# A change to a kernel

A Trainium2 kernel in Tile. Each change is traced through the code before it is run; then its result is given, and at the end why.

## The inputs

From the reference program:

~~~python
D_MODEL = 1024
BATCH = 1
SEQ = 512
DEPTH = 2
CHUNK = 64
N_MEM = 256
D_MIX = D_MODEL
D_A = D_MIX // 2
D_B = D_MIX - D_A
HGRN_KDIM = 128
HGRN_HEADS = D_A // HGRN_KDIM
HGRN_VDIM = D_A // HGRN_HEADS
POOL_WINDOWS = (2, 4, 8, 16)
POOL_GROUPS = len(POOL_WINDOWS)
POOL_CH = D_B // POOL_GROUPS
D_IN = 4 * D_A + D_B
D_FF = ((8 * D_MODEL // 3) + 127) // 128 * 128
XA_HEADS = 4
XA_HEAD_DIM = D_MODEL // XA_HEADS
EPS = 1e-6
kernel_name = 'hymba_hgrn2_pool_macaron_memxattn'
_drawn_inputs = setup_inputs
def setup_inputs(seed: int = 0) -> dict:
    key = jax.random.key(seed)
    ks = jax.random.split(key, 24)
    f32 = jnp.float32
    def nrm(k, shape, scale):
        return jax.random.normal(k, shape, f32) * scale
    def gain(k, shape):
        return 1.0 + 0.1 * jax.random.normal(k, shape, f32)
    L, D, F = DEPTH, D_MODEL, D_FF
    return {
        'x': nrm(ks[0], (BATCH, SEQ, D), 1.0),
        'mem': nrm(ks[1], (BATCH, N_MEM, D), 1.0),
        'ffn1_norm': gain(ks[2], (L, D)),
        'ffn1_w1': nrm(ks[3], (L, D, F), D ** -0.5),
        'ffn1_w3': nrm(ks[4], (L, D, F), D ** -0.5),
        'ffn1_w2': nrm(ks[5], (L, F, D), F ** -0.5),
        'mix_norm': gain(ks[6], (L, D)),
        'w_in': nrm(ks[7], (L, D, D_IN), D ** -0.5),
        'lb_logits': nrm(ks[8], (L, D_A), 1.0),
        'hgrn_norm': gain(ks[9], (L, D_A)),
        'pool_w': nrm(ks[10], (L, POOL_GROUPS, POOL_CH, POOL_CH), POOL_CH ** -0.5),
        'pool_scale': gain(ks[11], (L, D_B)),
        'w_out': nrm(ks[12], (L, D_MIX, D), D_MIX ** -0.5),
        'xa_norm': gain(ks[13], (L, D)),
        'mem_norm': gain(ks[14], (L, D)),
        'xa_wq': nrm(ks[15], (L, D, D), D ** -0.5),
        'xa_wkv': nrm(ks[16], (L, D, 2 * D), D ** -0.5),
        'xa_wo': nrm(ks[17], (L, D, D), D ** -0.5),
        'ffn2_norm': gain(ks[18], (L, D)),
        'ffn2_w1': nrm(ks[19], (L, D, F), D ** -0.5),
        'ffn2_w3': nrm(ks[20], (L, D, F), D ** -0.5),
        'ffn2_w2': nrm(ks[21], (L, F, D), F ** -0.5),
        'final_norm': gain(ks[22], (D,)),
    }
def setup_inputs(seed=0):
    import zlib
    import numpy as np
    out = dict(_drawn_inputs(seed))
    spreads = {}
    factors = {'xa_norm': 4.622, 'mem_norm': 3.164}
    for name, (base, spread) in spreads.items():
        noise = np.random.default_rng([zlib.crc32(name.encode()), seed]).standard_normal(out[name].shape)
        drawn = base * np.exp(spread * noise) if base else spread * noise
        out[name] = __import__('jax').numpy.asarray(drawn.astype(out[name].dtype))
    for name, factor in factors.items():
        out[name] = (out[name] * factor).astype(out[name].dtype)
    return out
~~~

## The kernel

This version passes the check below.

~~~python
from contextlib import ExitStack
import concourse.bass as bass
import concourse.tile as tile
from concourse import mybir
from concourse._compat import with_exitstack
F32 = mybir.dt.float32
F32R = mybir.dt.float32r
I32 = mybir.dt.int32
AF = mybir.ActivationFunctionType
ALU = mybir.AluOpType
AX = mybir.AxisListType
P = 128
D = 1024
T = 512
M = 256
L = 2
NK = D // P
NT = T // P
DA = 512
H = 4
FF = 2816
NJ = FF // P
EPS = 1e-6
XH = 4
XSCALE = 256.0 ** -0.5
SLOTS = 38
PLAIN = 6
PARTS = ((0, 8), (8, 16), (16, 22))
VECS = {"ffn1_norm": 8, "mix_norm": 8, "xa_norm": 8, "mem_norm": 8, "ffn2_norm": 8,
        "hgrn_norm": 4, "pool_scale": 4, "lb_logits": 4}
MASKS = (1, 2, 4, 8, 16, 32)
VROW = {}
NV = 0
for _name, _n in VECS.items():
    VROW[_name] = NV
    NV += L * _n
@with_exitstack
def trunk_kernel(ctx: ExitStack, tc: tile.TileContext, ap: dict, out: bass.AP):
    nc = tc.nc
    pe, act, dve, pool = nc.tensor, nc.scalar, nc.vector, nc.gpsimd
    const = ctx.enter_context(tc.tile_pool(name="const", bufs=1))
    sp = ctx.enter_context(tc.tile_pool(name="sp", bufs=SLOTS))
    tp = ctx.enter_context(tc.tile_pool(name="tp", bufs=2))
    sm = ctx.enter_context(tc.tile_pool(name="sm", bufs=3))
    pacc = ctx.enter_context(tc.tile_pool(name="pacc", bufs=4, space=bass.MemoryType.PSUM))
    pp = ctx.enter_context(tc.tile_pool(name="pp", bufs=4, space=bass.MemoryType.PSUM))
    def acc_tile():
        return pacc.tile([P, 512], F32, tag="acc", name="acc")
    def ps_tile():
        return pp.tile([P, 512], F32, tag="ps", name="ps")
    def h_pair():
        t = s_tile([P, 2, 512], F32R, "h")
        return t[:, 0], t[:, 1]
    def s_tile(shape, dt, name):
        return sp.tile(shape, dt, tag="s", name=name)
    def split(hi, lo, src, scale=None):
        if scale is None:
            act.copy(hi, src)
            dve.tensor_tensor(lo, src, hi.bitcast(F32), op=ALU.subtract)
        else:
            act.activation(hi, src, AF.Copy, scale=scale)
            dve.scalar_tensor_tensor(lo, src, scale, hi.bitcast(F32), op0=ALU.mult, op1=ALU.subtract)
    def mm3(o, a, b, start, stop, more=False):
        pe.matmul(o, a[0], b[0], start=start, stop=False, skip_group_check=more)
        pe.matmul(o, a[0], b[1], start=False, stop=False, skip_group_check=more)
        pe.matmul(o, a[1], b[0], start=False, stop=stop, skip_group_check=more)
    class Weights:
        SPLIT, LOAD = 3, 7
        def __init__(self):
            self.src, self.raw, self.hl, self.at, self.todo = [], {}, {}, 0, []
        def cols(self, w, c):
            self.src.append((w[c], NK, P))
        def block(self, w, c):
            self.src.append((w[c], w[c + 1]))
        def rows(self, w, k, n, lo, hi):
            self.src.append((w.rearrange("(k p) d -> p k d", p=P)[:, k:k + n, lo:hi], n, hi - lo))
        def project(self, w, nk, order=None):
            for half in range(2):
                for g in groups(nk, order):
                    self.rows(w, g[0], len(g), half * 512, (half + 1) * 512)
        def ahead(self, i, n):
            m = 0
            while i < len(self.src) and m < n:
                yield i
                m += 2 if len(self.src[i]) == 2 else 1
                i += 1
        def load(self, i):
            if i in self.raw or i in self.hl:
                return
            if len(self.src[i]) == 2:
                ts = []
                for src in self.src[i]:
                    t = s_tile([P, 1024], F32, "raw")
                    nc.sync.dma_start(t.rearrange("p (a b) -> p a b", b=P), src)
                    ts.append(t)
                self.raw[i] = ts
                return
            src, a, b = self.src[i]
            t = s_tile([P, 1024], F32, "raw")
            tv = t[:, :a * b].rearrange("p (a b) -> p a b", b=b)
            for c in range(0, a, a if i else a // 2):
                ce = c + (a if i else a // 2)
                nc.sync.dma_start(tv[:, c:ce], src[:, c:ce])
            self.raw[i] = t
        def cut(self, i):
            if i in self.hl:
                return
            self.load(i)
            raw = self.raw.pop(i)
            if len(self.src[i]) == 2:
                r1, r2 = raw
                halves = lambda t: (t[:, :512], t[:, 512:])
                a11, a12 = halves(r1)
                a21, a22 = halves(r2)
                pair = lambda: (s_tile([P, 1024], F32R, "whi"), s_tile([P, 1024], F32R, "wlo"))
                h0, l0 = pair()
                split(h0, l0, r1)
                yield
                s1 = s_tile([P, 1024], F32, "wsum")
                dve.tensor_tensor(s1[:, :512], a11, a21, op=ALU.add)
                dve.tensor_tensor(s1[:, 512:], a21, a22, op=ALU.add)
                yield
                h1, l1 = pair()
                split(h1, l1, s1)
                yield
                s2 = s_tile([P, 1024], F32, "wsum")
                dve.tensor_tensor(s2[:, :512], s1[:, 512:], a11, op=ALU.add)
                dve.tensor_tensor(s2[:, 512:], s2[:, :512], a12, op=ALU.add)
                yield
                h2, l2 = pair()
                split(h2, l2, s2)
                yield
                t = s_tile([P, 2, 512], F32R, "w22")
                split(t[:, 0], t[:, 1], a22)
                parts = [*zip(halves(h0) + halves(h1) + halves(h2), halves(l0) + halves(l1) + halves(l2)), (t[:, 0], t[:, 1])]
                self.hl[i] = dict(zip(("a11", "a12", "c1", "s1", "q", "f", "a22"),
                                      [tuple(x.rearrange("p (a b) -> p a b", b=P) for x in p) for p in parts]))
                yield
                return
            _, a, b = self.src[i]
            hi, lo = s_tile([P, 1024], F32R, "whi"), s_tile([P, 1024], F32R, "wlo")
            n = a * b
            step = n if i else n // 2
            for c in range(0, n, step):
                split(hi[:, c:c + step], lo[:, c:c + step], raw[:, c:c + step])
            self.hl[i] = tuple(t[:, :n].rearrange("p (a b) -> p a b", b=b) for t in (hi, lo))
            yield
        def step(self):
            while self.todo:
                if next(self.todo[0], self) is self:
                    self.todo.pop(0)
                else:
                    return
        def first(self):
            self.todo.append(self.cut(0))
            self.step()
        def next(self):
            i = self.at
            self.at += 1
            while self.todo:
                self.step()
            ahead = [*self.ahead(i, self.SPLIT)]
            if i + self.SPLIT == len(self.src) - 1:
                ahead.append(i + self.SPLIT)
            block = len(self.src[i]) == 2
            for j in ahead:
                if j not in self.hl:
                    self.todo.append(self.cut(j))
                    if not block or j == i:
                        while self.todo:
                            self.step()
            for j in self.ahead(i, self.LOAD):
                self.load(j)
            return self.hl.pop(i)
    def groups(nk, order=None):
        order = list(order or range(nk))
        return [order[i:i + 2] for i in range(0, nk, 2)]
    wts = Weights()
    MIX_OUT = [6, 7, 4, 5, 0, 1, 2, 3]
    POOL_ORDER = [3, 2, 1, 0]
    for l in range(L):
        for w1, w3, w2 in (("ffn1_w1", "ffn1_w3", "ffn1_w2"), ("ffn2_w1", "ffn2_w3", "ffn2_w2")):
            for lo, hi in PARTS:
                for j in range(lo, hi):
                    if j < PLAIN:
                        wts.cols(ap[w1][l], j)
                        wts.cols(ap[w3][l], j)
                    elif j % 2 == 0:
                        wts.block(ap[w1][l], j)
                        wts.block(ap[w3][l], j)
                if hi == NJ and w1 == "ffn2_w1" and l == L - 1:
                    for k in [*range(lo, hi)] * 2:
                        wts.rows(ap[w2][l], k, 1, 0, D)
                else:
                    wts.project(ap[w2][l][lo * P:hi * P, :], hi - lo)
            if w1 == "ffn1_w1":
                for c in (4, 5, 6, 7, 0, 1, 2, 3, 12, 13, 14, 15):
                    wts.cols(ap["w_in"][l], c)
                for k in range(0, NK, 2):
                    wts.rows(ap["w_in_v"][l], k, 2, 0, DA)
                for g in POOL_ORDER:
                    wts.cols(ap["w_in"][l], 16 + g)
                wts.project(ap["w_out"][l], NK, MIX_OUT)
                for c in range(NK):
                    wts.cols(ap["xa_wk"][l], c)
                for c in range(NK):
                    wts.cols(ap["xa_wq"][l], c)
                for k in range(NK):
                    wts.rows(ap["xa_wv"][l], k, 1, 0, D)
                wts.project(ap["xa_wo"][l], NK)
    xall = const.tile([P, NK, T], F32, name="xall")
    xT = [xall[:, d] for d in range(NK)]
    vec = const.tile([P, NV], F32, name="vec")
    nc.scalar.dma_start(vec, ap["vec"])
    wts.load(0)
    for c, ce in ((0, 1), (1, 2), (2, 4), (4, 6), (6, 8)):
        nc.sync.dma_start(xall[:, c:ce], ap["x"][:, c:ce])
        if c == 2:
            wts.load(1)
    fixed = const.tile([P, P + 16 + 64 * len(MASKS)], F32, name="fixed")
    nc.sync.dma_start(fixed, ap["fixed"])
    ident = fixed[:, :P]
    cnt = fixed[:, P:P + 16]
    masks = {}
    for i, m in enumerate(MASKS):
        masks[m] = fixed[:, P + 16 + 64 * i:P + 16 + 64 * (i + 1)].bitcast(I32)
    ones = const.tile([P, P], F32, name="ones")
    pool.memset(ones, 1.0)
    ones_r = const.tile([P, P], F32R, name="ones_r")
    act.copy(ones_r, ones)
    nhalf = const.tile([P, 4], F32, name="nhalf")
    pool.memset(nhalf, -0.5)
    def vcol(name, l, i):
        c = VROW[name] + VECS[name] * l + i
        return vec[:, c:c + 1]
    lbt = const.tile([P, L, H], F32, name="lbt")
    olb = const.tile([P, L, H], F32, name="olb")
    def lower_bounds():
        at = VROW["lb_logits"]
        lg = [vec[:, at + l * H:at + (l + 1) * H] for l in range(L)]
        lmx = sm.tile([P, H], F32, tag="lmx", name="lmx", bufs=1)
        le = sm.tile([P, L, H], F32, tag="le", name="le", bufs=1)
        lsum = sm.tile([P, H], F32, tag="lsum", name="lsum", bufs=1)
        dve.tensor_tensor(lmx, lg[0], lg[1], op=ALU.max)
        for l in range(L):
            dve.tensor_tensor(le[:, l], lg[l], lmx, op=ALU.subtract)
        act.activation(le, le, AF.Exp)
        dve.tensor_tensor(lsum, le[:, 0], le[:, 1], op=ALU.add)
        dve.reciprocal(lsum, lsum)
        for l in range(L):
            dve.tensor_tensor(le[:, l], le[:, l], lsum, op=ALU.mult)
        dve.tensor_tensor(lbt[:, 0], le[:, 0], le[:, 0], op=ALU.subtract)
        dve.tensor_tensor(lsum, le[:, 0], le[:, 1], op=ALU.add)
        dve.tensor_tensor(lbt[:, 1], lsum, le[:, 0], op=ALU.subtract)
        dve.tensor_scalar(olb, lbt, -1.0, 1.0, op0=ALU.mult, op1=ALU.add)
    memr = const.tile([P, M], F32, name="memr")
    def prepare_mem():
        mr = [s_tile([P, D], F32, "mraw") for _ in range(2)]
        for i in range(2):
            nc.sync.dma_start(mr[i], ap["mem"][i * P:(i + 1) * P, :])
        yield
        mss = sm.tile([P, 2], F32, tag="mss", name="mss", bufs=1)
        for i in range(2):
            junk = s_tile([P, D], F32, "mjunk")
            act.activation(junk, mr[i], AF.Square, accum_out=mss[:, i:i + 1])
        mrs = sm.tile([P, 2], F32, tag="mrs", name="mrs", bufs=1)
        dve.tensor_scalar(mss, mss, 1.0 / D, EPS, op0=ALU.mult, op1=ALU.add)
        pool.tensor_tensor(mrs, mss, nhalf[:, :2], op=ALU.pow)
        dg = diagonals(mrs, 2)
        yield
        pr = col_to_row(dg, 2)
        act.copy(memr, pr[:, :M])
    def col_rsqrt(sq, inv, tag, tile=acc_tile):
        ps = tile()
        for i in range(NT):
            pe.matmul(ps[:, i:i + 1], sq[:, i * P:(i + 1) * P], ones[:, 0:1], start=True, stop=True)
        v = sm.tile([P, NT], F32, tag="v", name="v")
        dve.tensor_scalar(v, ps[:, :NT], inv, EPS, op0=ALU.mult, op1=ALU.add)
        col = sm.tile([P, NT], F32, tag=tag, name=tag)
        pool.tensor_tensor(col, v, nhalf, op=ALU.pow)
        return col
    def diagonals(col, n=NT):
        dg = s_tile([P, 2, NT, P], F32R, "dg")
        hi = sm.tile([P, NT], F32R, tag="chi", name="chi")[:, :n]
        lo = sm.tile([P, NT], F32, tag="clo", name="clo")[:, :n]
        dve.tensor_copy(hi, col)
        dve.tensor_tensor(lo, col, hi.bitcast(F32), op=ALU.subtract)
        for i in range(n):
            dve.tensor_scalar(dg[:, 0, i], ident, hi[:, i:i + 1].bitcast(F32), None, op0=ALU.mult)
            dve.tensor_scalar(dg[:, 1, i], ident, lo[:, i:i + 1], None, op0=ALU.mult)
        return dg
    def col_to_row(dg, n=NT, tile=acc_tile):
        pr = tile()
        for c in range(2):
            pe.matmul(pr[:, :n * P], ones_r, dg[:, c, :n].rearrange("p a b -> p (a b)"), start=c == 0, stop=c == 1)
        return pr
    class Norm:
        def __init__(self, gain, l, row=True, late=2):
            self.gain, self.l, self.row, self.late = gain, l, row, late
            self.h = [None] * NK
            self.sq = None
            self.ticks = 0
            self.waiting = []
            self.r = self.col = None
        def add(self, d):
            self.part(d)
            self.square(d)
        def part(self, d):
            hi, lo = h_pair()
            split(hi, lo, xT[d], scale=vcol(self.gain, self.l, d))
            self.h[d] = (hi, lo)
        def square(self, d):
            s = tp.tile([P, T], F32, tag="sq", name="sq")
            act.activation(s, xT[d], AF.Square)
            if self.sq is None:
                self.sq = s
            else:
                a = tp.tile([P, T], F32, tag="sqa", name="sqa")
                pool.tensor_tensor(a, self.sq, s, op=ALU.add)
                self.sq = a
        def tick(self):
            self.ticks += 1
            if self.ticks == self.late:
                self.col = col_rsqrt(self.sq, 1.0 / D, "rcol")
                if self.row:
                    self.dg = diagonals(self.col)
            if self.ticks == self.late + 1 and self.row:
                pr = col_to_row(self.dg)
                self.r = tp.tile([P, T], F32, tag="rrow", name="rrow", bufs=1)
                act.copy(self.r, pr)
                for fn in self.waiting:
                    fn()
        def then(self, fn):
            if self.r is None:
                self.waiting.append(fn)
            else:
                fn()
    def project(nk, parts, f, after, order=None, tiles=(ps_tile, acc_tile), between=()):
        gs = groups(nk, order)
        between = list(between)
        late = []
        for half in range(2):
            accs = [tiles[half]() for _ in range(4)]
            for gi, g in enumerate(gs):
                whl = wts.next()
                n = len(g)
                last = gi == len(gs) - 1
                todo = [(c, e) for e in range(n) for c in range(4)]
                if last:
                    todo = [(c, e) for c in range(4) for e in range(n)]
                for c, e in todo:
                    a = (whl[0][:, e, c * P:(c + 1) * P], whl[1][:, e, c * P:(c + 1) * P])
                    mm3(accs[c], a, parts[g[e]], start=gi == 0 and e == 0, stop=last and e == n - 1)
                    if last and e == n - 1:
                        d = half * 4 + c
                        dve.scalar_tensor_tensor(xT[d], accs[c], f, xT[d], op0=ALU.mult, op1=ALU.add)
                        if half:
                            after(d)
                        else:
                            late.append(d)
                if between:
                    between.pop(0)()
                if half:
                    for d in late[:2]:
                        after(d)
                    late = late[2:]
    def col_matmul(ps, parts, n=T):
        whl = wts.next()
        for k in range(NK):
            mm3(ps[:, :n], (whl[0][:, k, :], whl[1][:, k, :]), parts[k], start=k == 0, stop=k == NK - 1)
    HT = T // 2
    class Pairs:
        def __init__(self, norm):
            self.norm = norm
            self.b = {f: tuple(s_tile([P, 4, HT], F32R, f"b{e}") for e in "hl")
                      for f in ("b11", "b21", "b22", "t1", "t2", "t3", "t4")}
            self.open = None
        def operands(self):
            n = self.norm
            top, low = ([s_tile([P, 2, T], F32, x) for _ in range(2)] for x in ("top", "low"))
            def scaled(ts, d0):
                for e in range(4):
                    dve.scalar_tensor_tensor(ts[e // 2][:, e % 2], xT[d0 + e], vcol(n.gain, n.l, d0 + e), n.r,
                                             op0=ALU.mult, op1=ALU.mult)
            def part(ts, half):
                return [t[:, :, half * HT:(half + 1) * HT] for t in ts]
            def cut(f, ts):
                hi, lo = self.b[f]
                if len(ts) == 1:
                    split(hi, lo, ts[0])
                else:
                    for i, t in enumerate(ts):
                        split(hi[:, 2 * i:2 * i + 2], lo[:, 2 * i:2 * i + 2], t)
            def sums(fn, a, b):
                t = s_tile([P, 4, HT], F32, "bsum")
                for i in range(2):
                    fn(t[:, 2 * i:2 * i + 2], a[i], b[i])
                return t
            def less(o, a, b):
                dve.tensor_tensor(o, a, b, op=ALU.subtract)
            def both(o, a, b):
                dve.scalar_tensor_tensor(o, a, -1.0, b, op0=ALU.mult, op1=ALU.subtract)
            two = lambda t: [t[:, 0:2], t[:, 2:4]]
            scaled(top, 0)
            b11, b12 = part(top, 0), part(top, 1)
            cut("b11", b11)
            t1 = sums(less, b11, b12)
            cut("t1", [t1])
            yield
            scaled(low, 4)
            b21, b22 = part(low, 0), part(low, 1)
            cut("b21", b21)
            t2 = sums(both, two(t1), b22)
            cut("t2", [t2])
            yield
            cut("b22", b22)
            cut("t3", [sums(less, b22, b12)])
            yield
            cut("t4", [sums(both, two(t2), b21)])
        def product(self, ps, a, b, start):
            a, b = self.w[a], self.b[b]
            for k in range(4):
                mm3(ps[:, :HT], (a[0][:, k], a[1][:, k]), (b[0][:, k], b[1][:, k]), start=start and k == 0, stop=k == 3,
                    more=not start)
        def keep(self, ps):
            t = tp.tile([P, HT], F32, tag="keep", name="keep", bufs=6)
            act.copy(t, ps[:, :HT])
            return t
        def block(self, out):
            w = wts.next()
            last, self.open = self.open, None
            self.w = w
            z, y, x = ps_tile(), acc_tile(), acc_tile()
            self.product(z, "a11", "b11", True)
            c1 = self.keep(z)
            wts.step()
            if last:
                last[0]()
            self.w = w
            self.product(y, "s1", "t1", True)
            p5 = self.keep(y)
            wts.step()
            self.product(x, "a12", "b21", True)
            out.add(0, 0, x, c1)
            wts.step()
            if last:
                last[1]()
            self.w = w
            self.product(z, "q", "t2", False)
            u = self.keep(z)
            wts.step()
            self.product(y, "f", "b22", False)
            out.add(0, 1, y, u)
            wts.step()
            def third():
                self.w = w
                self.product(z, "c1", "t3", False)
                out.add(1, 1, z, p5)
            def fourth():
                self.w = w
                self.product(z, "a22", "t4", False)
                out.done(z)
            self.open = third, fourth
        def close(self):
            for fn in self.open or ():
                fn()
            self.open = None
    class Gate:
        def __init__(self):
            self.t = [tp.tile([P, T], F32, tag="gate", name="gate", bufs=4) for _ in range(2)]
        def add(self, i, half, ps, t):
            o = self.t[i][:, half * HT:(half + 1) * HT]
            dve.tensor_tensor(o, ps[:, :HT], t, op=ALU.add)
            if half:
                o = self.t[0] if i == 0 else o
                act.activation(o, o, AF.Silu, scale=-1.0 if i else 1.0)
        def done(self, ps):
            act.activation(self.t[1][:, :HT], ps[:, :HT], AF.Silu, scale=-1.0)
    class Up:
        def __init__(self, gate, a):
            self.gate = gate
            self.a = a
            self.t = [tp.tile([P, T], F32, tag="up", name="up", bufs=3) for _ in range(2)]
        def add(self, i, half, ps, t):
            o = self.t[i][:, half * HT:(half + 1) * HT]
            dve.tensor_tensor(o, ps[:, :HT], t, op=ALU.add)
            if i:
                dve.scalar_tensor_tensor(o, o, -1.0, self.gate.t[1][:, HT:], op0=ALU.mult, op1=ALU.mult)
            elif half:
                dve.tensor_tensor(self.t[0], self.t[0], self.gate.t[0], op=ALU.mult)
                split(self.a[0][0], self.a[0][1], self.t[0])
        def done(self, ps):
            dve.scalar_tensor_tensor(self.t[1][:, :HT], ps[:, :HT], -1.0, self.gate.t[1][:, :HT], op0=ALU.mult, op1=ALU.mult)
            split(self.a[1][0], self.a[1][1], self.t[1])
    def ffn(norm, after, start=None, between=None):
        pairs = None
        for lo, hi in PARTS:
            a = []
            for j in range(lo, hi):
                if j >= PLAIN:
                    ahl = s_tile([P, 2, T], F32R, "ahl")
                    a.append((ahl[:, 0], ahl[:, 1]))
                    if j % 2:
                        gate = Gate()
                        pairs.block(gate)
                        pairs.block(Up(gate, a[-2:]))
                        if between:
                            next(between, None)
                    continue
                if start and j < 2:
                    if j == 0:
                        first = start(norm)
                    p1, p3 = first[2 * j:2 * j + 2]
                else:
                    p1, p3 = ps_tile(), None
                    col_matmul(p1, norm.h)
                norm.tick()
                t1 = tp.tile([P, T], F32, tag="gate", name="t1", bufs=4)
                def left(p1=p1, t1=t1):
                    dve.tensor_tensor(t1, p1, norm.r, op=ALU.mult)
                    act.activation(t1, t1, AF.Silu)
                norm.then(left)
                if p3 is None:
                    p3 = ps_tile()
                    col_matmul(p3, norm.h)
                norm.tick()
                t3 = tp.tile([P, T], F32, tag="up", name="t3", bufs=3)
                ahl = s_tile([P, 2, T], F32R, "ahl")
                def right(p3=p3, t1=t1, t3=t3, ahl=ahl):
                    dve.tensor_tensor(t3, p3, norm.r, op=ALU.mult)
                    pool.tensor_tensor(t3, t1, t3, op=ALU.mult)
                    split(ahl[:, 0], ahl[:, 1], t3)
                norm.then(right)
                a.append((ahl[:, 0], ahl[:, 1]))
                if between:
                    next(between, None)
                if j == 1:
                    pairs = Pairs(norm)
                    operands = pairs.operands()
                if j:
                    next(operands, None)
            for _ in operands:
                pass
            pairs.close()
            if hi == NJ and after is None:
                return a
            project(hi - lo, a, 0.5, after if hi == NJ else (lambda d: None), tiles=(acc_tile, ps_tile))
    def mix(l, norm, after):
        f = [s_tile([P, 2, T], F32, "f") for _ in range(2)]
        kg = [s_tile([P, 2, T], F32, "kg") for _ in range(2)]
        q = [s_tile([P, 2, T], F32, "q") for _ in range(2)]
        qf = [s_tile([P, 2, T], F32, "qf") for _ in range(2)]
        atd = [s_tile([P, 2, NT, P], F32, "atd") for _ in range(2)]
        pw = s_tile([P, 4, P], F32, "pw")
        nc.sync.dma_start(pw, ap["pool_w"][l])
        for h in range(H):
            ps = ps_tile()
            col_matmul(ps, norm.h)
            norm.tick()
            def forget(h=h, ps=ps):
                z = tp.tile([P, T], F32, tag="gate", name="z", bufs=4)
                sn = tp.tile([P, T], F32, tag="up", name="sn", bufs=3)
                dve.tensor_tensor(z, ps, norm.r, op=ALU.mult)
                act.activation(sn, z, AF.Sigmoid, scale=-1.0)
                act.activation(z, z, AF.Sigmoid)
                dve.tensor_scalar(f[h // 2][:, h % 2], z, olb[:, l, h:h + 1], lbt[:, l, h:h + 1], op0=ALU.mult, op1=ALU.add)
                dve.tensor_scalar(kg[h // 2][:, h % 2], sn, olb[:, l, h:h + 1], None, op0=ALU.mult)
            norm.then(forget)
        r = norm.r
        for h in range(H):
            ps = ps_tile()
            col_matmul(ps, norm.h)
            dve.tensor_tensor(q[h // 2][:, h % 2], ps, r, op=ALU.mult)
            pool.tensor_tensor(qf[h // 2][:, h % 2], q[h // 2][:, h % 2], f[h // 2][:, h % 2], op=ALU.mult)
        off = [None] * H
        def products(a, b):
            t = tp.tile([P, T], F32, tag="sq", name="qk")
            hl = s_tile([P, 2, T], F32R, "qkp")
            pool.tensor_tensor(t if len(a.shape) == 2 else t.rearrange("p (h n) -> p h n", h=2), a, b, op=ALU.mult)
            split(hl[:, 0], hl[:, 1], t)
            return hl
        def column_sums(ps, hl):
            for c in range(2):
                pe.matmul(ps, ones_r, hl[:, c], start=c == 0, stop=c == 1)
        def place(g, m, ps):
            for hh in range(2):
                o = atd[g][:, hh].rearrange("p i (b e j) -> p i b e j", e=2, j=m)
                src = ps[:, hh * 256:(hh + 1) * 256].rearrange("p (i b j) -> p i b j", i=NT, j=m)
                mk = masks[m].rearrange("p (b j) -> p b j", j=m)
                for i in range(NT):
                    dve.copy_predicated(o[:, i, :, 1, :], mk, src[:, i])
        def levels():
            tot = f
            odd = [qf[g].rearrange("p h (n e) -> p h n e", e=2)[:, :, :, 1] for g in range(2)]
            even = [kg[g].rearrange("p h (n e) -> p h n e", e=2)[:, :, :, 0] for g in range(2)]
            near = [[products(q[g][:, hh], kg[g][:, hh]) for hh in range(2)] + [products(odd[g], even[g])] for g in range(2)]
            yield
            for m in (1, 2, 4, 8, 16, 32, 64, 128, 256):
                nb = T // (2 * m)
                tots = [None, None]
                for g in range(2):
                    if m == 1:
                        for hh in range(2):
                            ps = ps_tile()
                            column_sums(ps, near[g][hh])
                            dve.tensor_tensor(atd[g][:, hh], ps.rearrange("p (i t) -> p i t", t=P),
                                              ident.rearrange("p (o t) -> p o t", o=1).broadcast_to([P, NT, P]), op=ALU.mult)
                            yield
                        ps = ps_tile()
                        column_sums(ps, near[g][2])
                        place(g, m, ps)
                    elif m <= 32:
                        ps = ps_tile()
                        for hh in range(2):
                            for i in range(NT):
                                sl = slice(i * P, (i + 1) * P)
                                rhs = qf[g][:, hh, sl].rearrange("p (b e j) -> p b e j", e=2, j=m)[:, :, 1, :]
                                o = ps[:, (hh * NT + i) * 64:(hh * NT + i + 1) * 64]
                                pe.matmul(o, kg[g][:, hh, sl], rhs, start=True, stop=True)
                        place(g, m, ps)
                    elif m == 64:
                        ps = ps_tile()
                        for hh in range(2):
                            for i in range(NT):
                                a = kg[g][:, hh, i * P:i * P + 64]
                                b = qf[g][:, hh, i * P + 64:(i + 1) * P]
                                pe.matmul(ps[0:64, (hh * NT + i) * 64:(hh * NT + i + 1) * 64], a, b, start=True, stop=True)
                        dve.tensor_copy(atd[g][0:64, :, :, 64:128].rearrange("p h i t -> p (h i) t"),
                                        ps[0:64, :].rearrange("p (x t) -> p x t", t=64))
                    elif m == 128:
                        ps = ps_tile()
                        for hh in range(2):
                            off[2 * g + hh] = s_tile([P, 768], F32, "off")
                            for e in range(2):
                                a = kg[g][:, hh, 2 * e * P:(2 * e + 1) * P]
                                b = qf[g][:, hh, (2 * e + 1) * P:(2 * e + 2) * P]
                                pe.matmul(ps[:, (hh * 2 + e) * P:(hh * 2 + e + 1) * P], a, b, start=True, stop=True)
                        for hh in range(2):
                            act.copy(off[2 * g + hh][:, 0:128], ps[:, hh * 256:hh * 256 + 128])
                            act.copy(off[2 * g + hh][:, 640:768], ps[:, hh * 256 + 128:hh * 256 + 256])
                    else:
                        for hh in range(2):
                            ps = ps_tile()
                            for e in range(2):
                                pe.matmul(ps[:, e * 256:(e + 1) * 256], kg[g][:, hh, e * P:(e + 1) * P],
                                          qf[g][:, hh, 256:512], start=True, stop=True)
                            act.copy(off[2 * g + hh][:, 128:640], ps)
                    if m < 256:
                        tv = tot[g].rearrange("p h (b e) -> p h b e", e=2)
                        kv = kg[g].rearrange("p h (b e j) -> p h b e j", e=2, j=m)
                        qv = qf[g].rearrange("p h (b e j) -> p h b e j", e=2, j=m)
                        for hh in range(2):
                            dve.tensor_tensor(kv[:, hh, :, 0, :], kv[:, hh, :, 0, :],
                                              tv[:, hh, :, 1:2].broadcast_to([P, nb, m]), op=ALU.mult)
                            dve.tensor_tensor(qv[:, hh, :, 1, :], qv[:, hh, :, 1, :],
                                              tv[:, hh, :, 0:1].broadcast_to([P, nb, m]), op=ALU.mult)
                        nt_ = s_tile([P, 2, nb], F32, "tot") if m == 1 else sm.tile([P, 2, nb], F32, tag=f"tot{m}", name="tot", bufs=2)
                        dve.tensor_tensor(nt_, tv[:, :, :, 0], tv[:, :, :, 1], op=ALU.mult)
                        tots[g] = nt_
                    yield
                tot = tots
        lev = levels()
        def step(n=1):
            for _ in range(n):
                next(lev, None)
        step()
        sg = [s_tile([P, 2, T], F32, "sg") for _ in range(2)]
        for h in range(H):
            ps = ps_tile()
            col_matmul(ps, norm.h)
            t1 = tp.tile([P, T], F32, tag="gate", name="gz", bufs=4)
            t3 = tp.tile([P, T], F32, tag="up", name="gs", bufs=3)
            dve.tensor_tensor(t1, ps, r, op=ALU.mult)
            act.activation(t3, t1, AF.Sigmoid)
            pool.tensor_tensor(sg[h // 2][:, h % 2], t1, t3, op=ALU.mult)
            step(2)
        v = [s_tile([P, 2, DA], F32, "v") for _ in range(2)]
        accs = [acc_tile() for _ in range(NT)]
        for k2 in range(NK // 2):
            wh, wl = wts.next()
            for e in range(2):
                k = 2 * k2 + e
                for i in range(NT):
                    sl = slice(i * P, (i + 1) * P)
                    mm3(accs[i], (norm.h[k][0][:, sl], norm.h[k][1][:, sl]), (wh[:, e], wl[:, e]),
                        start=k == 0, stop=k == NK - 1)
            step(2)
        for i in range(NT):
            dve.tensor_scalar(v[i // 2][:, i % 2], accs[i], norm.col[:, i:i + 1], None, op0=ALU.mult)
        parts = [None] * NK
        pts = {}
        for g in POOL_ORDER:
            win = 2 ** (g + 1)
            ps = ps_tile()
            col_matmul(ps, norm.h)
            u, sa, sb = (s_tile([P, 16 + T], F32, x) for x in ("u", "sa", "sb"))
            for t in (u, sa, sb):
                pool.memset(t[:, :16], 0.0)
            dve.tensor_tensor(u[:, 16:], ps, r, op=ALU.mult)
            src, dst, w_ = u, sa, 1
            while w_ < win:
                pool.tensor_tensor(dst[:, 16:], src[:, 16:], src[:, 16 - w_:16 + T - w_], op=ALU.add)
                src, dst = dst, (sb if dst is sa else sa)
                w_ *= 2
            pt = tp.tile([P, T], F32, tag="gate" if g % 2 else "up", name="pt", bufs=4 if g % 2 else 3)
            dve.scalar_tensor_tensor(pt, src[:, 16:], 1.0 / win, u[:, 16:], op0=ALU.mult, op1=ALU.subtract)
            dve.tensor_tensor(pt[:, :win], src[:, 16:16 + win], cnt[:, :win], op=ALU.mult)
            dve.tensor_tensor(pt[:, :win], pt[:, :win], u[:, 16:16 + win], op=ALU.subtract)
            pts[g] = pt
            step(1)
        for _ in lev:
            pass
        def pooled(g):
            ps = ps_tile()
            pe.matmul(ps, pw[:, g], pts[g], start=True, stop=True)
            hi, lo = h_pair()
            split(hi, lo, ps, scale=vcol("pool_scale", l, g))
            parts[4 + g] = (hi, lo)
        o, sq, dg = [None] * H, [None] * H, [None] * H
        def read(h):
            ps = ps_tile()
            d0 = atd[h // 2][:, h % 2]
            vs = [v[i // 2][:, i % 2, h * P:(h + 1) * P] for i in range(NT)]
            col = [0, 384, 640]
            for i in range(NT):
                if i < 3:
                    n = (3 - i) * P
                    pe.matmul(ps[:, (i + 1) * P:], vs[i], off[h][:, col[i]:col[i] + n], start=i == 0, stop=False)
                pe.matmul(ps[:, i * P:(i + 1) * P], vs[i], d0[:, i], start=False, stop=i == NT - 1)
            sq[h] = tp.tile([P, T], F32, tag="sq", name="osq")
            act.activation(sq[h], ps, AF.Square)
            o[h] = tp.tile([P, T], F32, tag="gate" if h % 2 else "up", name="o", bufs=4 if h % 2 else 3)
            dve.scalar_tensor_tensor(o[h], ps, vcol("hgrn_norm", l, h), sg[h // 2][:, h % 2], op0=ALU.mult, op1=ALU.mult)
        def scale(h):
            dg[h] = diagonals(col_rsqrt(sq[h], 1.0 / P, "ocol", ps_tile))
        def emit(h):
            pr = col_to_row(dg[h], tile=ps_tile)
            dve.tensor_tensor(o[h], o[h], pr, op=ALU.mult)
            hi, lo = h_pair()
            split(hi, lo, o[h])
            parts[h] = (hi, lo)
        pooled(3), pooled(2), read(0), pooled(1), read(1), scale(0), pooled(0), read(2), scale(1), emit(0)
        read(3), scale(2), emit(1)
        project(NK, parts, 1.0, after, order=MIX_OUT, tiles=(acc_tile, acc_tile),
                between=[lambda: (scale(3), emit(2)), lambda: emit(3)])
    def xattn(l, norm, after):
        mn = []
        for k2 in range(NK // 2):
            mt = s_tile([P, 2, M], F32, "mt")
            nc.sync.dma_start(mt, ap["memT"][:, 2 * k2:2 * k2 + 2])
            dve.tensor_tensor(mt, mt, memr.rearrange("p (o m) -> p o m", o=1).broadcast_to([P, 2, M]), op=ALU.mult)
            t = s_tile([P, 2, 2, M], F32R, "mn")
            for e in range(2):
                k = 2 * k2 + e
                split(t[:, 0, e], t[:, 1, e], mt[:, e], scale=vcol("mem_norm", l, k))
                mn.append((t[:, 0, e], t[:, 1, e]))
        kT = []
        for c in range(NK):
            ps = ps_tile()
            col_matmul(ps, mn, n=M)
            if c % 2 == 0:
                t = s_tile([P, 2, 2, M], F32R, "kT")
            split(t[:, 0, c % 2], t[:, 1, c % 2], ps[:, :M])
            kT.append((t[:, 0, c % 2], t[:, 1, c % 2]))
            if c % 3 == 2:
                norm.tick()
        qT = []
        for c in range(NK):
            ps = ps_tile()
            col_matmul(ps, norm.h)
            t = s_tile([P, 2, T], F32R, "qT")
            split(t[:, 0], t[:, 1], ps)
            qT.append((t[:, 0], t[:, 1]))
        sr = sm.tile([P, NT], F32, tag="sr", name="sr", bufs=2)
        dve.tensor_scalar(sr, norm.col, XSCALE, None, op0=ALU.mult)
        pr = []
        for i in range(NT):
            sl = slice(i * P, (i + 1) * P)
            pi = s_tile([P, XH, M], F32, "p")
            mx = sm.tile([P, XH], F32, tag="mx", name="mx")
            su = sm.tile([P, XH], F32, tag="su", name="su")
            for hp_ in range(2):
                ps = ps_tile()
                for hh in range(2):
                    h = 2 * hp_ + hh
                    for c in range(2):
                        x = qT[2 * h + c]
                        mm3(ps[:, hh * M:(hh + 1) * M], (x[0][:, sl], x[1][:, sl]), kT[2 * h + c], start=c == 0, stop=c == 1)
                dve.reduce_max(mx[:, 2 * hp_:2 * hp_ + 2], ps.rearrange("p (h m) -> p h m", m=M), axis=AX.X)
                nb_ = mx[:, 2 * hp_:2 * hp_ + 2]
                dve.tensor_scalar(nb_, nb_, sr[:, i:i + 1], -1.0, op0=ALU.mult, op1=ALU.mult)
                for hh in range(2):
                    h = 2 * hp_ + hh
                    act.activation(pi[:, h], ps[:, hh * M:(hh + 1) * M], AF.Exp, bias=mx[:, h:h + 1], scale=sr[:, i:i + 1],
                                   accum_out=su[:, h:h + 1])
            dve.reciprocal(su, su)
            for h in range(XH):
                dve.tensor_scalar(pi[:, h], pi[:, h], su[:, h:h + 1], None, op0=ALU.mult)
            pr.append(pi)
        v = [(s_tile([P, D], F32R, "vh"), s_tile([P, D], F32R, "vl")) for _ in range(2)]
        accs = [acc_tile() for _ in range(4)]
        for k in range(NK):
            wh, wl = wts.next()
            last = k == NK - 1
            for hf in range(2):
                cs = slice(hf * 512, (hf + 1) * 512)
                for i in range(2):
                    sl = slice(i * P, (i + 1) * P)
                    mm3(accs[2 * hf + i], (mn[k][0][:, sl], mn[k][1][:, sl]), (wh[:, 0, cs], wl[:, 0, cs]),
                        start=k == 0, stop=last)
                    if last:
                        split(v[i][0][:, cs], v[i][1][:, cs], accs[2 * hf + i])
        parts = []
        pT = {}
        def turn(h):
            pT[h] = []
            for mc in range(2):
                ps = ps_tile()
                for i in range(NT):
                    pe.transpose(ps[:, i * P:(i + 1) * P], pr[i][:, h, mc * P:(mc + 1) * P], ident)
                t = s_tile([P, 2, T], F32R, "pT")
                split(t[:, 0], t[:, 1], ps)
                pT[h].append((t[:, 0], t[:, 1]))
        def read(h):
            for dc in range(2):
                ps = acc_tile()
                cs = slice(h * 256 + dc * P, h * 256 + (dc + 1) * P)
                for mc in range(2):
                    mm3(ps, (v[mc][0][:, cs], v[mc][1][:, cs]), pT[h][mc], start=mc == 0, stop=mc == 1)
                hi, lo = h_pair()
                split(hi, lo, ps)
                parts.append((hi, lo))
        turn(0), turn(1), read(0), turn(2), read(1), turn(3), read(2), read(3)
        project(NK, parts, 1.0, after)
    def finish(a):
        n = len(a)
        gain = s_tile([P, D], F32, "gain")
        nc.scalar.dma_start(gain, ap["final_norm"].broadcast_to([P, D]))
        y = [s_tile([P, D], F32, "y") for _ in range(NT)]
        ss = sm.tile([P, NT, 2], F32, tag="fss", name="fss", bufs=1)
        for i in range(NT):
            for hf in range(2):
                ps = ps_tile()
                for c in range(4):
                    pe.transpose(ps[:, c * P:(c + 1) * P], xT[hf * 4 + c][:, i * P:(i + 1) * P], ident)
                act.copy(y[i][:, hf * 512:(hf + 1) * 512], ps)
        tiles = (acc_tile, ps_tile)
        for half in range(2):
            mine = (2 * half, 2 * half + 1)
            accs = {(i, hf): tiles[half]() for i in mine for hf in range(2)}
            w = {}
            tail = [[n - 2, n - 1]] if half else [[n - 2], [n - 1]]
            for js in [[j] for j in range(n - 2)] + tail:
                for j in js:
                    w[j] = wts.next()
                for i in mine:
                    sl = slice(i * P, (i + 1) * P)
                    final = half and i == mine[1]
                    for hf in range(2):
                        cs = slice(hf * 512, (hf + 1) * 512)
                        for j in js:
                            mm3(accs[i, hf], (a[j][0][:, sl], a[j][1][:, sl]), (w[j][0][:, 0, cs], w[j][1][:, 0, cs]),
                                start=j == 0, stop=j == n - 1)
                        if js[-1] < n - 1:
                            continue
                        yi = y[i][:, cs]
                        dve.scalar_tensor_tensor(yi, accs[i, hf], 0.5, yi, op0=ALU.mult, op1=ALU.add)
                        sq = tp.tile([P, 512], F32, tag="sq", name="fsq")
                        act.activation(sq, yi, AF.Square, accum_out=ss[:, i, hf:hf + 1])
                        if not final:
                            pool.tensor_tensor(yi, yi, gain[:, cs], op=ALU.mult)
                    if js[-1] < n - 1:
                        continue
                    y0, y1 = y[i][:, :512], y[i][:, 512:]
                    if final:
                        dve.tensor_tensor(y0, y0, gain[:, :512], op=ALU.mult)
                    v = sm.tile([P, 1], F32, tag="fv", name="fv")
                    dve.tensor_tensor(v, ss[:, i, 0:1], ss[:, i, 1:2], op=ALU.add)
                    dve.tensor_scalar(v, v, 1.0 / D, EPS, op0=ALU.mult, op1=ALU.add)
                    col = sm.tile([P, 1], F32, tag="fcol", name="fcol")
                    pool.tensor_tensor(col, v, nhalf[:, 0:1], op=ALU.pow)
                    act.activation(y0, y0, AF.Copy, scale=col)
                    nc.scalar.dma_start(out[0, sl, :512], y0)
                    if final:
                        dve.scalar_tensor_tensor(y1, y1, col, gain[:, 512:], op0=ALU.mult, op1=ALU.mult)
                    else:
                        dve.tensor_scalar(y1, y1, col, None, op0=ALU.mult)
                    nc.sync.dma_start(out[0, sl, 512:], y1)
    norm = Norm("ffn1_norm", 0, late=3)
    wts.first()
    for d in range(NK):
        norm.part(d)
    for d in range(NK):
        norm.square(d)
    def begin(norm):
        ps = [ps_tile(), ps_tile(), ps_tile(), acc_tile()]
        w = {}
        for p, k2 in ((0, 0), (0, 1), (1, 0), (1, 1), (0, 2), (1, 2), (0, 3), (1, 3),
                      (2, 0), (2, 1), (2, 2), (2, 3), (3, 0), (3, 1), (3, 2), (3, 3)):
            if p not in w:
                w[p] = wts.next()
            for k in (2 * k2, 2 * k2 + 1):
                mm3(ps[p], (w[p][0][:, k], w[p][1][:, k]), norm.h[k], start=k == 0, stop=k == NK - 1)
        return ps
    def early():
        mem = prepare_mem()
        next(mem)
        yield
        yield
        lower_bounds()
        yield
        yield from mem
    for l in range(L):
        nxt = Norm("mix_norm", l)
        if l == 0:
            ffn(norm, nxt.add, start=begin, between=early())
        else:
            ffn(norm, nxt.add)
        norm, nxt = nxt, Norm("xa_norm", l, row=False)
        mix(l, norm, nxt.add)
        norm, nxt = nxt, Norm("ffn2_norm", l)
        xattn(l, norm, nxt.add)
        norm = nxt
        if l + 1 < L:
            nxt = Norm("ffn1_norm", l + 1)
            ffn(norm, nxt.add)
            norm = nxt
        else:
            finish(ffn(norm, None))
def _layout(inputs):
    import numpy as np
    a = {n: np.asarray(v) for n, v in inputs.items()}
    def cols(w):
        return w.reshape(L, NK, P, -1, P).transpose(0, 3, 2, 1, 4)
    def parts(x):
        return x.T.reshape(NK, P, -1).transpose(1, 0, 2)
    o = {"x": parts(a["x"][0]), "mem": a["mem"][0], "memT": parts(a["mem"][0])}
    s, t = np.arange(P)[:, None], np.arange(64)[None]
    pairs = [(s // (2 * m) == t // m) & (s // m % 2 == 0) for m in MASKS]
    o["fixed"] = np.concatenate([np.eye(P), np.broadcast_to(1 / np.arange(1, 17), (P, 16))] + pairs, 1).astype("float32")
    o["vec"] = np.concatenate([a[n].reshape(-1, P) for n in VECS]).T
    o["final_norm"] = a["final_norm"].reshape(1, D)
    for n in ("ffn1_w1", "ffn1_w3", "ffn2_w1", "ffn2_w3", "w_in", "xa_wq"):
        o[n] = cols(a[n])
    o["w_in_v"] = a["w_in"][:, :, 2 * DA:3 * DA]
    o["xa_wk"] = cols(a["xa_wkv"][:, :, :D])
    o["xa_wv"] = a["xa_wkv"][:, :, D:]
    o["pool_w"] = a["pool_w"].transpose(0, 2, 1, 3)
    for n in ("ffn1_w2", "ffn2_w2", "w_out", "xa_wo"):
        o[n] = a[n]
    return {n: np.ascontiguousarray(v) for n, v in o.items()}
def kernel(**inputs):
    import concourse.bacc as _bacc
    import concourse.tile as _tile
    from concourse.bass_utils import run_bass_kernel_spmd as _run
    nc = _bacc.Bacc("TRN2", target_bir_lowering=False, num_devices=1)
    arrays, args = {}, {}
    for name, a in _layout(inputs).items():
        arrays[f"in_{name}_dram"] = a
        args[name] = nc.dram_tensor(f"in_{name}_dram", a.shape, mybir.dt.from_np(a.dtype), kind="ExternalInput").ap()
    out = nc.dram_tensor("out_0_dram", (1, T, D), F32, kind="ExternalOutput").ap()
    with _tile.TileContext(nc, schedule_with_timeline_sim=True) as tc:
        trunk_kernel(tc, args, out)
    r = _run(nc, [arrays], core_ids=[0])
    return r.results[0]["out_0_dram"]
~~~

## The check

Each version is built for the chip and then run in the instruction-level simulator with its race detector on. The run must end, and the outputs must be finite and agree with the reference within bounds. A version can fail by a data race, a semaphore race, a deadlock, NaN or inf, wrong values, a read of memory that it has not written, or a refusal by the build. The simulator fills memory that was never written with NaN and refuses most reads of bytes that still belong to an earlier tile. Tile gives a tile its slot at its first write; tiles of one tag take their slots in the order in which the code first writes them, while other ready work may be reordered; a deadlock over slots is found when the kernel is built.

## Change 1, to the kernel above

~~~diff
--- before.py
+++ after.py
@@ -24,7 +24,7 @@
 XH = 4
 XSCALE = 256.0 ** -0.5
 SLOTS = 38
-PLAIN = 6
+PLAIN = 4
 PARTS = ((0, 8), (8, 16), (16, 22))
 VECS = {"ffn1_norm": 8, "mix_norm": 8, "xa_norm": 8, "mem_norm": 8, "ffn2_norm": 8,
         "hgrn_norm": 4, "pool_scale": 4, "lb_logits": 4}
@@ -88,12 +88,15 @@
             if i in self.raw or i in self.hl:
                 return
             if len(self.src[i]) == 2:
-                ts = []
-                for src in self.src[i]:
-                    t = s_tile([P, 1024], F32, "raw")
-                    nc.sync.dma_start(t.rearrange("p (a b) -> p a b", b=P), src)
-                    ts.append(t)
-                self.raw[i] = ts
+                c1, c2 = self.src[i]
+                s1, t1 = s_tile([P, NK, P], F32, "wsum"), s_tile([P, NK, P], F32, "raw")
+                t2 = s_tile([P, 4, P], F32, "raw")
+                nc.sync.dma_start(s1[:, :4], c1[:, :4])
+                nc.sync.dma_start(s1[:, 4:], c2[:, :4])
+                nc.sync.dma_start(t1, c1)
+                nc.sync.dma_start(t2, c2[:, 4:])
+                nc.gpsimd.dma_start(s1, c2, accum_op=ALU.add)
+                self.raw[i] = [t.rearrange("p a b -> p (a b)") for t in (t1, t2, s1)]
                 return
             src, a, b = self.src[i]
             t = s_tile([P, 1024], F32, "raw")
@@ -108,17 +111,12 @@
             self.load(i)
             raw = self.raw.pop(i)
             if len(self.src[i]) == 2:
-                r1, r2 = raw
+                r1, a22, s1 = raw
                 halves = lambda t: (t[:, :512], t[:, 512:])
                 a11, a12 = halves(r1)
-                a21, a22 = halves(r2)
                 pair = lambda: (s_tile([P, 1024], F32R, "whi"), s_tile([P, 1024], F32R, "wlo"))
                 h0, l0 = pair()
                 split(h0, l0, r1)
-                yield
-                s1 = s_tile([P, 1024], F32, "wsum")
-                dve.tensor_tensor(s1[:, :512], a11, a21, op=ALU.add)
-                dve.tensor_tensor(s1[:, 512:], a21, a22, op=ALU.add)
                 yield
                 h1, l1 = pair()
                 split(h1, l1, s1)
@@ -498,6 +496,8 @@
             a = []
             for j in range(lo, hi):
                 if j >= PLAIN:
+                    for _ in operands:
+                        pass
                     ahl = s_tile([P, 2, T], F32R, "ahl")
                     a.append((ahl[:, 0], ahl[:, 1]))
                     if j % 2:
@@ -539,8 +539,6 @@
                     operands = pairs.operands()
                 if j:
                     next(operands, None)
-            for _ in operands:
-                pass
             pairs.close()
             if hi == NJ and after is None:
                 return a
~~~

### Trace

1. The diff, hunk by hunk.
   - `PLAIN = 4`: FF blocks 4 and 5 move from plain columns to the paired path, in both the source list and `ffn`.
   - `load`: a block now makes three tag `s` tiles: `s1` [P,8,P], `t1` [P,8,P] and `t2` [P,4,P]. Four copies go on `nc.sync`, and one accumulating DMA goes on `nc.gpsimd`.
   - `cut`: it unpacks `r1, a22, s1`, and loses `a21`, the "wsum" tile for the first sums, two DVE adds and one `yield`.
   - `ffn`: draining `operands` moves from the end of the part to the start of each `j >= PLAIN`.

2. Values of `s1`. In the old code, columns :512 were a11+a21 and columns 512: were a21+a22. With `c1` holding a11|a12 and `c2` holding a21|a22, `s1[:, :4]` receives a11 and `s1[:, 4:]` receives `c2[:, :4]`, which is a21. Adding the whole of `c2` gives a11+a21 and a21+a22, the same sums. `t2` is `c2[:, 4:]`, which is a22: 512 columns, matching `split(t[:, 0], t[:, 1], a22)`. The flattening `"p a b -> p (a b)"` gives [P,1024], [P,512] and [P,1024], returned in the order that `r1, a22, s1` unpacks.

3. Is `a21` still read? The later lines use `s1[:, 512:]`, `a11`, `s2[:, :512]`, `a12` and `a22`. Nothing names `a21` or `r2`.

4. Is the accumulating DMA legal? The Trainium skill's DMA page puts per-element accumulation on SWDGE only, and this one is issued from `nc.gpsimd`. Source and destination are both fp32 and no cast is asked for. The destination names each element once, with 4 KiB per partition on 128 partitions; a 1024-element run is below the 2048-element CCE limit.

5. Is it ordered? The same page warns that queue order is no substitute for the completion semaphore when an accumulate touches bytes another DMA writes. Here the two filling copies run on the SP queue and the add on the Pool queue. All three name the tile `s1`, so Tile records write-after-write edges from both copies and waits for their completions. Then `split(h1, l1, s1)` and the s2 add read `s1` after its last writer. The accumulate's own read covers exactly the bytes it writes, so those edges order it too. No unwritten byte of `s1` is read, since blocks :4 and 4: cover all eight.

6. Generator steps. `cut` now yields after h0/l0, h1/l1, s2, h2/l2 and w22: five. `block` calls `wts.step()` five times, and `next` drains the exhausted generator with `while self.todo`. `self.hl[i]` is set before the fifth yield. One step fewer does no harm.

7. Consumption order. `__init__` order for part one is cols w1/w3 for j=0..3, then blocks at j=4 and 6. `ffn` consumes eight columns, then two blocks at j=5 and two at j=7. `PLAIN` is even, so each pair begins on an even j. `begin` uses only the first four columns.

8. Can the slots (38 of tag `s`) deadlock? A raw block now costs 3 rather than 2. Take the `next` for w1 column 3: SPLIT reaches w1_3, w3_3 and block A, and LOAD reaches blocks B and C.
   - Held: b11, t1, b21, t2 (8), top/low (4), `a` 0..2 (3), A cut (7), and B and C raw (6): 28.
   - On top are `norm.h` (8) and the two columns (4), which gives 40. That exceeds 38 in code order. Does the release of those 12 depend on a later slot? Both column matmuls need only `norm.h` and hl tiles already cut, with PSUM outputs, so they can run first and free the 12.

9. Then the tail of j=3. After ahl 3 the 28 become 29. In the first FFN two `mraw` tiles are also live, and two `mjunk` raise this to 33; afterwards only `dg` stays, giving 30. Draining the operands adds b22 (32), a bsum (33) and t3 (35). bsum and top then fall away, and t4 needs another bsum and two slots, so the count stays at or below 36. It fits.

10. j=2 in the first FFN, during its operands: `h` 8, `a` 3, top 2, b 4, w1_3/w3_3 hl 4, raw A and B 6, mraw 2: 29. Low makes 31, b21 33, bsum 34, t2 36. Still within 38, and `h` is freeable besides.

11. A middle trip, the block w1 at j=13. Raw i+1, i+2, i+3 take 9, b 14, `a` at most 4: 27. The current block's 7 and the previous block's c1/a22 (3) give 37, and h0/l0 would give 39. Is that a cycle? The products of the current block and `third`/`fourth` write PSUM from operands already in place; none waits for h0/l0 of the next block. Those ten can be freed, and the next cut adds at most 5 while its raws remain: 32.

12. The last block of the part, w3 at j=15: b 14, `a` 6, five group raws and one cut group, 27 plus the freeable current block (7) and the previous block's c1/a22 (3): 37. In the project that follows, at the fourth group from the end: b 14, `a` 8, hl 6, raw 1, blocks A and B raw 6: 35. When block A is cut at the next-to-last group, the remaining groups are already cut, so `a` is releasable.

13. Moved drain. For j=4, `operands` ends before any `pairs.block`, so t3, b22 and t4 are written before reads. Previously four calls at j=1..4 finished it before block j=7. It also precedes `project`, which rewrites `xT`. In parts two and three the exhausted generator does nothing. `norm.r` exists by the fourth tick, in j=1.

14. `early()` is advanced at j=0,1,2,3 and then at j=5 after the blocks, so five advances remain and `memr` is written before `xattn`.

15. Precision: two more of 22 blocks per FFN use the fast product, with hi/lo splits unchanged; `s1` is still one fp32 add. This should move the error only slightly.

16. Weighing. The riskiest access is `nc.gpsimd.dma_start(s1, c2, accum_op=ALU.add)`; Tile's edges on `s1` from the two sync copies close it. The second risk is slots, where the code-order excess consists of tiles whose last readers need no later slot. No fault was found; the version is expected to pass, with residual doubt over slots and the error bound.

Verdict before the run: it passes the check (chance of passing: 82 in 100).

### Result

The version passed the check.

## Why change 1 passed

A near version failed with a data race:

~~~text
RaceCondition: Single-core race (core 0)
READ(bh_358) without proper synchronization with prior op WRITE(raw_695) that updates DMAHW2_49 to 80, but this READ only waited on DMAHW2_49 >= 64. The prior op is SDMA packets on HWDGE queue of SP (qSPDynamicHW) engines 0,1,2,3,4,5,6,7,8,9,10,11,12,13,14,15 (#33 on engine 0).
Prior Instruction I-696 :  SP DMACopy wait:S[PE_49]>=281 out=[dt.float32@raw_695_set:[[1024, 128], [512, 2], [1, 512]]] in=[dt.float32@in_ffn1_w2_dram_set:[[1024, 128], [131072, 2], [1, 512]]] queue=qSPDynamicHW mode=Copy oob_is_err=True cce_op=AluOpType.bypass single_packet=False ant_dge_precooked=True  update:S[DMAHW2_49]+=16
[cut]
~~~

From that version to this one:

~~~diff
--- before.py
+++ after.py
@@ -497,4 +497,6 @@
             for j in range(lo, hi):
                 if j >= PLAIN:
+                    for _ in operands:
+                        pass
                     ahl = s_tile([P, 2, T], F32R, "ahl")
                     a.append((ahl[:, 0], ahl[:, 1]))
@@ -538,6 +540,4 @@
                 if j:
                     next(operands, None)
-            for _ in operands:
-                pass
             pairs.close()
             if hi == NJ and after is None:
~~~

The easiest place to break was the last of the `operands` generator. Each plain j from 1 calls `next(operands, None)`. With `PLAIN = 6` that is five calls, and the fourth already writes t4 before the first block at j=5+2=7. With `PLAIN = 4` only j=1, 2 and 3 call it: b11/t1, b21/t2, b22/t3. t4 is left over, while blocks now start at j=5. The second block there runs the first block's `fourth`, whose `self.product(z, "a22", "t4", False)` reads t4.

The line that keeps this right is `for _ in operands: pass` at the start of each `j >= PLAIN`: t4 is written at j=4, before any `pairs.block`.

The near version drained after the j loop. Three `fourth` calls (w1 and w3 of j=5, w1 of j=7) then precede t4's first write in the code, so the reads have no earlier write of their own tile to wait for. The message fits: `READ(bh_358)` meets `WRITE(raw_695)`, an `ffn1_w2` load, and waited for `DMAHW2_49 >= 64` rather than 80. That bh_358 is t4's hi half is likely; only the name "bh" is printed, but t4 is the only pair written late. The rule, a write in code before the first read, comes from the code and the stated first-write slot rule.

The trace in hindsight. The forecast was right. Step 13 decided it: "`operands` ends before any `pairs.block`".

False steps; the slot counts leave out the fp32 bsum kept for the next stage:
- Step 7, "`__init__` order": `Weights.__init__` only makes empty lists; the source order is set by the `for l in range(L)` loop that calls `wts.cols` and `wts.block`. The order given is right.
- Step 8, "28" and "40": t2's bsum is still needed by t4, so 29 and 41.
- Step 9, "Draining the operands adds b22": the third `next` at j=3 writes b22 and t3; the drain writes t4 alone. Its "29", "33" and "30" are 30, 34 and 31; the peak of 36 stands.
- Step 10, "29", "31", "33" and "34": t1's bsum is live too, so 30, 32, 34 and 35; "t2 36" stands.

The pass settles the open doubts over slots at build and over the error bound. For the accumulating DMA it settles the simulator only; on a chip it is not run.

To carry over. When a constant moves work from a loop that also advances a generator, count the `next` calls left and check that every tile the generator writes is written in code before the first consumer, including deferred closures such as `fourth`.
